# Transformer encoder block with two attention branches and a mixture-of-experts layer

A Trainium2 kernel in Tile, and a series of changes to it. Each change is traced through the code, then its result is given.

The kernel normalises 1024 tokens and projects them on PE, with operands split into high and low F32R parts. Branch A runs eight heads over all keys. Branch B runs eight heads over keys of the same residue modulo 4 and over a local window. `attend` is a generator that traces a front (scores and weights) for each step and a back (values) `ahead` steps later, with preparation of later heads in between. Python loops interleave these generators with the projections, and then an output projection and routed experts follow. Tile derives the semaphores from the traced accesses and hands PSUM banks and SBUF slots out by tag.

## The inputs

The reference program's inputs, by name, type and shape:

~~~text
x: float32 [1, 1024, 1024]
norm1_g: float32 [1, 1024]
w_in: float32 [1, 1024, 2304]
q_norm_g: float32 [1, 64]
k_norm_g: float32 [1, 64]
out_norm_a_g: float32 [1, 512]
out_norm_b_g: float32 [1, 512]
w_out: float32 [1, 1024, 1024]
norm2_g: float32 [1, 1024]
router_group_w: float32 [1, 1024, 4]
router_group_b: float32 [1, 4]
router_expert_w: float32 [1, 1024, 32]
router_expert_b: float32 [1, 32]
w_gate: float32 [1, 32, 1024, 512]
w_up: float32 [1, 32, 1024, 512]
w_down: float32 [1, 32, 512, 1024]
final_norm_g: float32 [1024]
~~~

## The kernel

This version passes the check below. Parts that the changes do not touch are left out, as marked.

~~~python
import math
from contextlib import ExitStack
import itertools
import numpy as np
import concourse.bass as bass
import concourse.tile as tile
from concourse import mybir
from concourse.bass import ds
from concourse._compat import with_exitstack
F32 = mybir.dt.float32
F32R = mybir.dt.float32r
BF = mybir.dt.bfloat16
I32 = mybir.dt.int32
U32 = mybir.dt.uint32
AF = mybir.ActivationFunctionType
OP = mybir.AluOpType
AX = mybir.AxisListType
P = 128
S = 1024
D = 1024
NT = S // P
HD = 64
NE = 32
FE = 512
EPS = 1e-6
NEG = -1e30
FAR = 1 << 20
RATE = 2.3
NX = 3
LATE = 1
IDLE = 3
SH_P, SH_P2, SH_S2 = 0.3, 0.2, 0.9
JV = 6
WH, WL, RB = 3, 3, 6
MID = 2
RATE_O = 1.0
RA = 1
RC = 21
KR = 5
ON_G = (0, 3)
PAT = (0, 1, 0, 1, 1, 1, 1, 1)
PATL = (0, 2, 2, 2, 0, 0, 0, 0)
MAXC = 1024
def _window(j):
    return min(max(128 * j - 64, 0), S - 256)
def _tables():
    p = np.arange(P)
    tok = 128 * np.arange(NT)[None, :] + p[:, None]
    def inv_freq(dim):
        e = np.arange(0, dim, 2, dtype=np.float32) / np.float32(dim)
        return np.float32(1.0) / np.power(10000.0, e.astype(np.float64)).astype(np.float32)
    def rot(ang):
        c, s = np.cos(ang.astype(np.float64)), np.sin(ang.astype(np.float64))
        return np.concatenate([c, c, -s, s], -1).astype(np.float32)
    fa, fb = inv_freq(32), inv_freq(64)
    row, col = (tok // 64).astype(np.float32), (tok % 64).astype(np.float32)
    tab_a = rot(np.concatenate([row[..., None] * fa, col[..., None] * fa], -1))
    tab_b = rot(tok.astype(np.float32)[..., None] * fb)
    def add(mult):
        return np.where(mult == 2, 8 * math.log(2.0), np.where(mult == 1, 0.0, NEG)).astype(np.float32)
    q = np.arange(256)
    cls = []
    for t in range(2):
        k = 128 * t + p
        near = np.abs(k[:, None] - q[None, :]) <= 64
        same = (k[:, None] - q[None, :]) % 4 == 0
        cls.append(add(near.astype(int) + same))
    band = []
    for j in (0, 1, 1, 7):
        near = np.abs((128 * j + p)[:, None] - (_window(j) + q)[None, :]) <= 64
        band.append(add(near.astype(int)))
    masks = np.stack(cls + band, 1)
    eye = np.eye(P, dtype=np.float32)
    tri = (p[:, None] < p[None, :]).astype(np.float32)
    small = np.zeros((P, 64), np.float32)
    small[:, 0:32] = np.arange(32)
    small[:, 32] = 128.0 * (1 + p // 32)
# ... lines 78 to 83 left out
    mats = np.concatenate([eye, tri, small, slots], 1)
    back = (p[None, None, :] == 4 * (p % 32)[:, None, None] + np.arange(4)[None, :, None]).astype(np.float32)
    return {"tab_a": tab_a, "tab_b": tab_b, "masks": masks.astype(np.float32), "mats": mats, "back": back}
def _dram(t, offset, ap):
    return bass.AP(tensor=t.tensor, offset=t.offset + offset, ap=ap)
def _all(t, n, offset=0):
    return _dram(t, offset, [[0, P], [1, n]])
def _tokens(t, j):
    return t[0, P * j:P * j + P]
@with_exitstack
def tile_encoder(ctx, tc, I, out):
    nc = tc.nc
    V, A, G, T = nc.vector, nc.scalar, nc.gpsimd, nc.tensor
    def act(o, i, f=AF.Copy, **kw):
        A.activation(o, i, f, **kw)
    def rstd(o, ss, n):
        G.tensor_scalar(o, ss, 1.0 / n, EPS, op0=OP.mult, op1=OP.add)
        return G.tensor_tensor(o, o, small[:, 36:36 + o.shape[1]], op=OP.pow).ins
    def split(hi, lo, src, eng=None):
        act(hi, src)
        (eng or V).tensor_tensor(lo, src, hi, op=OP.subtract)
    const = ctx.enter_context(tc.tile_pool(name="const", bufs=1))
    dram = ctx.enter_context(tc.tile_pool(name="dram", bufs=1, space=bass.MemoryType.DRAM))
    psum = {}
    def banks_for(stack, **bufs):
        psum.clear()
        pool = stack.enter_context(tc.tile_pool(name="psum", bufs=1, space=bass.MemoryType.PSUM))
        for tag, n in bufs.items():
            psum[tag] = (pool, n)
    turn = itertools.cycle(("i0", "i1"))
    names = {}
    def bank(tag, shape, dt=F32, name=None):
        tag = next(turn) if tag == "ip" else names.get(tag, tag)
        pool, n = psum[tag]
        return pool.tile(shape, dt, tag=tag, name=name or f"ps_{tag}", bufs=n)
    mats = const.tile([P, 448], F32, name="mats")
    A.dma_start(mats, I["mats"])
    eye, tri, small, slots = mats[:, 0:128], mats[:, 128:256], mats[:, 256:320], mats[:, 320:448]
    eyer = const.tile([P, P], F32R, name="eyer")
    V.tensor_copy(eyer, eye)
    trib = const.tile([P, P], BF, name="trib")
    V.tensor_copy(trib, tri)
    oneb = const.tile([P, P], BF, name="oneb")
    V.memset(oneb, 1.0)
    bq_d = dram.tile([8, P, NT, 3 * HD], F32, name="bq_d")
    bk_d = dram.tile([8, P, NT, 2 * HD], F32, name="bk_d")
    bv_d = dram.tile([2, S, 512], F32, name="bv_d")
    xn_d = dram.tile([S, D], F32, name="xn_d")
    y_d = dram.tile([S, D], F32, name="y_d")
    slot_d = [dram.tile([MAXC * NE, 2], I32, name=f"slot_d{i}") for i in range(4)]
    more_d = dram.tile([256, 4], I32, name="more_d")
    count = const.tile([1, 1], I32, name="count")
    proj = ctx.enter_context(tc.tile_pool(name="proj", bufs=1))
    q_a = proj.tile([P, NT, 512], F32, name="q_a")
# ... lines 138 to 141 left out
    inp = inx.enter_context(tc.tile_pool(name="inp", bufs=1, side="right"))
    inp2 = inx.enter_context(tc.tile_pool(name="inp2", bufs=3, side="right"))
    u_hi = [inp.tile([P, 8, P], F32R, name=f"uh{j}") for j in range(NT)]
    u_lo = [inp.tile([P, 8, P], F32R, name=f"ul{j}") for j in range(NT)]
    tab_b = inp.tile([P, NT, 128], F32, name="tab_b")
    tab_q = inp.tile([P, NT, 128], F32, name="tab_q")
    kst = att.enter_context(tc.tile_pool(name="kst", bufs=2))
# ... lines 149 to 152 left out
    def load_chunk(n):
        w_raw[n] = []
        for kk in range(4):
            raw = inp2.tile([P, 2, 256], F32, name="raw", bufs=5)
            nc.sync.dma_start(raw, _dram(I["w_in"], kk * 256 * 2304 + chunks[n][2],
                                         [[2304, P], [P * 2304, 2], [1, 256]]))
            w_raw[n].append(raw)
    def split_chunk(n):
        w_in[n] = []
        for kk in range(4):
            wh = inp2.tile([P, 2, 256], F32R, name="wih", bufs=6)
            wl = inp2.tile([P, 2, 256], F32R, name="wil", bufs=6)
            split(wh, wl, w_raw[n][kk])
            w_in[n].append((wh, wl))
    def rotary(q, tab, tmp):
        heads = q.shape[2]
        t = tmp.rearrange("p (j h a d) -> p j h a d", j=2, a=2, d=32)[:, :, :heads]
        for j in range(2):
            qv = q[:, j].rearrange("p h (a d) -> p h a d", a=2)
            for a in range(2):
                s = tab[:, j, None, 64 + 32 * a:96 + 32 * a].to_broadcast([P, heads, 32])
                V.tensor_tensor(t[:, j, :, a], qv[:, :, 1 - a], s, op=OP.mult)
        for j in range(2):
            c = tab[:, j, None, 0:64].to_broadcast([P, heads, HD])
            V.tensor_tensor(q[:, j], q[:, j], c, op=OP.mult)
            V.tensor_tensor(q[:, j], q[:, j], t[:, j].rearrange("p h a d -> p h (a d)"), op=OP.add)
    def norm_rotary(q, tab):
        heads = q.shape[2]
        tmp = inp2.tile([P, 512], F32, name="rot", bufs=1)
        t = tmp.rearrange("p (j h d) -> p j h d", j=2, d=HD)[:, :, :heads]
        r = inp2.tile([P, 2, 8], F32, name="rq")
# ... lines 184 to 191 left out
    def job(n, jp):
        ps = bank("ip", [P, 2, 256])
        for k in range(8):
            wh, wl = (w[:, k % 2] for w in w_in[n][k // 2])
            for jj in range(2):
                j = 2 * jp + jj
                T.matmul(ps[:, jj], u_hi[j][:, k], wh, start=(k == 0 and jj == 0), stop=False, skip_group_check=True)
                T.matmul(ps[:, jj], u_hi[j][:, k], wl, start=False, stop=False, skip_group_check=True)
                T.matmul(ps[:, jj], u_lo[j][:, k], wh, start=False, stop=(k == 7), skip_group_check=True)
            yield
        what, c0, _ = chunks[n]
# ... lines 203 to 209 left out
        else:
            t = inp2.tile([P, 2, 256], F32, name="stage", bufs=2)
            act(t, ps)
            if what < 2:
                tmp = inp2.tile([P, 512], F32, name="rot", bufs=1)
                rotary(t.rearrange("p j (h d) -> p j h d", d=HD), tab_b[:, js], tmp)
            th = inp2.tile([P, 2, 256], F32R, name="sth", bufs=1)
            tl = t.bitcast(F32R)
            split(th, tl, t)
            if what == 2:
                for part, src in enumerate((th, tl)):
                    nc.sync.dma_start(bv_d[part, 256 * jp:256 * jp + 256, c0:c0 + 256].rearrange("(j p) c -> p j c", p=P),
                                      src.bitcast(F32))
            else:
                for part, src in enumerate((th, th, tl) if what == 0 else (tl, th)):
                    to = (bq_d, bk_d)[what][c0 // 64:c0 // 64 + 4, :, js, HD * part:HD * part + HD]
                    for jj in range(2):
                        nc.sync.dma_start(to[:, :, jj].rearrange("h p d -> p h d"),
                                          src[:, jj].bitcast(F32).rearrange("p (h d) -> p h d", d=HD))
        yield
    def run(g):
        for _ in g:
            pass
    def flipped(dst, src, rows):
        for b in range(2):
            ps = bank("x", [P, 4, P], F32R)
            for i in range(4):
                T.transpose(ps[:rows, i], src[:, 4 * b + i], eyer)
            act(dst[:rows, 512 * b:512 * b + 512].rearrange("p (j i) -> p j i", j=4), ps[:rows])
            yield
    def keys(src, kst, tmp):
        st = tmp.tile([P, NT, 2, HD], F32R, name="k_st", bufs=1)
        split(st[:, :, 0], st[:, :, 1], src)
        k2 = kst.tile([P, S], F32R, name="k2")
        k1 = kst.tile([66, S], F32R, name="k1")
        with tc.issue_after(rows_x[NT - 1][2]):
            G.memset(k1[64:66].bitcast(F32), 1.0)
        yield from flipped(k2, st.rearrange("p j a d -> p j (a d)"), P)
        act(k1[0:64], k2[0:64])
        yield
        return k2, k1
    def queries(src, qst):
        qh = qst.tile([P, NT, 2, HD], F32R, name="q_st", bufs=1)
        ql = qst.tile([P, NT, 66], F32R, name="ql_st")
        act(qh, src[:, :, None, :].to_broadcast([P, NT, 2, HD]))
        V.tensor_tensor(ql[:, :, 0:64], src, qh[:, :, 0], op=OP.subtract)
        q2 = qst.tile([P, S], F32R, name="q2")
        yield from flipped(q2, qh.rearrange("p j a d -> p j (a d)"), P)
        return q2, ql
    def shifts(ql, m, qst):
        t = qst.tile([P, NT], F32, name="negm")
        V.tensor_scalar(t, m, -1.0, None, op0=OP.mult)
        V.tensor_copy(ql[:, :, 64], t)
        V.tensor_tensor(ql[:, :, 65], t, ql[:, :, 64], op=OP.subtract)
        q1 = qst.tile([66, S], F32R, name="q1")
        yield from flipped(q1, ql, 66)
        return q1
    first = ExitStack()
    f1 = first.enter_context(tc.tile_pool(name="f1", bufs=1))
    f2 = first.enter_context(tc.tile_pool(name="f2", bufs=2))
    tab_k = f1.tile([P, NT, 128], F32, name="tab_k")
    kv_a = f1.tile([P, NT, 256], F32, name="kv_a")
    g1 = f1.tile([P, D], F32, name="g1")
    rows_x = {}
    def first_sums(j):
        x = f2.tile([P, D], F32, name="x", bufs=3)
        nc.sync.dma_start(x, _tokens(I["x"], j))
        ss = f2.tile([P, 2], F32, name="ss", bufs=3)
        junk = f2.tile([P, D], BF, name="junk", bufs=1)
        act(junk, x, AF.Square, accum_out=ss[:, 0:1])
        rows_x[j] = x, ss, rstd(ss[:, 1:2], ss[:, 0:1], D)
# ... lines 281 to 285 left out
    gq = f1.tile([P, 4, HD], F32, name="gq")
# ... lines 287 to 289 left out
    for j in range(NT):
# ... lines 291 to 295 left out
        u = f2.tile([P, D], F32, name="u")
# ... lines 297 to 302 left out
        if j == 1:
            split_chunk(0)
            with tc.issue_after(rows_x[2][2]):
                for n in range(2):
                    for a in range(2):
# ... lines 308 to 310 left out
        if j % 2:
            run(job(0, j // 2))
    load_chunk(1)
    split_chunk(1)
    init = f1.tile([P, NE * MAXC // P, 2], I32, name="init")
    with tc.issue_after(rows_x[NT - 1][2]):
        G.memset(init, 0)
        G.iota(init[:, :, 0], pattern=[[1, NE * MAXC // P]], base=FAR, channel_multiplier=NE * MAXC // P)
# ... lines 319 to 321 left out
    def prepare_keys():
        for g in range(2):
            k2, k1 = yield from keys(kv_a[:, :, 64 * g:64 * g + 64], kst, f1)
            v = kst.tile([P, NT, P], F32R, name="v_st")
            split(v[:, :, 0:64], v[:, :, 64:128], kv_a[:, :, 128 + 64 * g:192 + 64 * g])
            kv[g] = k2, k1, v
            yield
    todo = prepare_keys()
    for jp in range(4):
        run(job(1, jp))
        for _ in range(2):
            next(todo, None)
    run(todo)
    first.close()
    def rest_of_projection():
        for n in range(2, 9):
            if n not in w_raw:
                load_chunk(n)
            split_chunk(n)
            if n + 1 < 9:
                load_chunk(n + 1)
            for jp in range(4):
                yield from job(n, jp)
    part = {"pl": SH_P, "s": 1.0}
    owed = {"pl": 0.0, "s": 0.0}
    def engine(what):
        owed[what] += part[what]
        if owed[what] < 0.999:
            return V
        owed[what] -= 1
        return G
    def weights(p, s, pp):
        ph = pp.tile([P, 512], F32R, name="ph", bufs=3)
        pl = pp.tile([P, 512], F32R, name="pl", bufs=3)
        act(p, s, AF.Exp, scale=0.125)
        act(ph, p)
        engine("pl").tensor_tensor(pl, p, ph, op=OP.subtract)
        return ph, pl
    def attend(n, stages, steps, ahead, pace):
        state, at = {}, {}
        def stage(k, h):
            state[h] = yield from stages[k](h, state.get(h))
        def advance(g, times):
            for _ in range(times):
                if next(g, g) is g:
                    return False
            return True
        d = len(stages)
        for h in range(d):
            for k in range(d - h):
                yield from stage(k, h)
        waiting = []
        for h in range(n):
            coming = [stage(d - 1 - a, h + 1 + a) for a in range(d) if h + 1 + a < n]
            for front, back in steps(h, state.pop(h)):
                front()
                waiting.append(back)
                if len(waiting) > ahead:
                    waiting.pop(0)()
                for _ in range(pace):
                    if coming:
                        g = coming.pop(0)
                        if advance(g, 1):
                            coming.append(g)
                yield
            for g in coming:
                yield from g
        for back in waiting:
            back()
    qst = att.enter_context(tc.tile_pool(name="qst", bufs=2))
    pp = att.enter_context(tc.tile_pool(name="pp", bufs=2))
    onef = const.tile([P, 2], F32, name="onef")
    V.memset(onef, 1.0)
    eye2 = const.tile([P, HD], F32, name="eye2")
    V.tensor_tensor(eye2, eye[:, 0:64], eye[:, 64:128], op=OP.add)
    def prepare_a(h, _):
        k2, k1, v = kv[h // 4]
        q2, ql = yield from queries(q_a[:, :, 64 * h:64 * h + 64], qst)
        m2 = qst.tile([P, NT, 2], F32, name="m2")
# ... lines 401 to 406 left out
        m = qst.tile([P, NT], F32, name="m")
# ... lines 408 to 410 left out
    def steps_a(h, state):
# ... lines 412 to 414 left out
        for b in range(2):
            qs = slice(512 * b, 512 * b + 512)
            st = {}
            def front(kt, qs=qs, st=st):
                ks = slice(128 * kt, 128 * kt + 128)
                ps = bank("b", [P, 512])
                T.matmul(ps, k2[:, ks], q2[:, qs], start=True, stop=False)
                T.matmul(ps, k1[:, ks], q1[:, qs], start=False, stop=True)
                p = pp.tile([P, 512], F32, name="p", bufs=3)
                st[kt] = weights(p, ps, pp)
                if kt == 0:
                    st["p"] = p
                elif kt == 1:
                    st["s"] = pp.tile([P, 512], F32, name="psum")
                    engine("s").tensor_tensor(st["s"], st["p"], p, op=OP.add)
                else:
                    engine("s").tensor_tensor(st["s"], st["s"], p, op=OP.add)
            def back(kt, b=b, st=st):
# ... lines 433 to 435 left out
                ph, pl = st[kt]
                T.matmul(po, v[:, kt], ph, start=(kt == 0), stop=False, skip_group_check=True)
                T.matmul(po[0:64], v[:, kt, 0:64], pl, start=False, stop=(kt == NT - 1), skip_group_check=True)
                if kt == NT - 1:
                    o = pp.tile([P, 512], F32, name="o", bufs=1)
# ... lines 441 to 445 left out
                    r = pp.tile([P, 4], F32, name="rden")
                    V.reciprocal(r, ps[:, :, 64])
                    V.tensor_tensor(q_a[:, 4 * b:4 * b + 4, 64 * h:64 * h + 64], ps[:, :, 0:64],
                                    r[:, :, None].to_broadcast([P, 4, HD]), op=OP.mult)
            todo += [(lambda kt=kt, f=front: f(kt), lambda kt=kt, f=back: f(kt)) for kt in range(NT)]
        return todo
    turns = attend(8, [prepare_a], steps_a, 2, 1)
    side = rest_of_projection()
    due = 0.0
    while side is not None:
        next(turns, None)
        due += RATE
        while due >= 1:
            due -= 1
            if next(side, side) is side:
                side = None
                break
    part.update(pl=SH_P2, s=SH_S2)
    inx.close()
    obp = ctx.enter_context(tc.tile_pool(name="obp", bufs=1, side="right"))
    o_b = [obp.tile([P, 2, 512], F32, name=f"o_b{i}") for i in range(4)]
    NQ = 3 * HD + 2
    sizes = [D] * 9 + [2 * NT * NQ, NT * NQ + 4 * P]
    keep = ExitStack()
    def spot(i):
        return tc.tile_pool(name=f"spot{i}", bufs=1, side="right")
    pools = [keep.enter_context(spot(i)) for i in range(len(sizes))]
    k_st, *pairs, q20 = [pools[i].tile([P, n], F32R, name=f"keep{i}") for i, n in enumerate(sizes[:-1])]
    q1b = pools[-1].tile([P, NT * NQ], F32R, name="q1b")
    back_m = pools[-1].tile([P, 4, P], F32, name="back")
# ... lines 476 to 483 left out
    mcon = attb.enter_context(tc.tile_pool(name="mcon", bufs=1, side="right"))
    qst2 = attb.enter_context(tc.tile_pool(name="qst2", bufs=2, side="right"))
    pp2 = attb.enter_context(tc.tile_pool(name="pp2", bufs=2, side="right"))
    masks = mcon.tile([P, 6, 256], F32, name="masks")
# ... lines 488 to 490 left out
    v_w = mcon.tile([P, NT, 129], F32R, name="v_w")
    v_c = mcon.tile([P, 4, 2, 129], F32R, name="v_c")
# ... lines 493 to 496 left out
    def load_v(h, what):
        for part in range(2 if h < 8 else 0):
            to, hs = slice(65 * part, 65 * part + 64), slice(64 * h, 64 * h + 64)
            if what == "w":
                nc.sync.dma_start(v_w[:, :, to].bitcast(F32), bv_d[part, :, hs].rearrange("(j p) c -> p j c", p=P))
            else:
                for c in range(4):
                    nc.sync.dma_start(v_c[:, c, :, to].bitcast(F32),
                                      bv_d[part, c::4, hs].rearrange("(t i) d -> i t d", t=2))
    def load_b(h):
        if h < 8:
            nc.sync.dma_start(k_st.bitcast(F32), bk_d[h])
            nc.sync.dma_start(q_st[h % 3][:, :, 0:192].bitcast(F32), bq_d[h])
    def prepare_b(h, _):
# ... lines 511 to 518 left out
        k2 = k2s[h % 3]
        yield from flipped(k2, k, P)
        q2 = q2s[h % 3]
        yield from flipped(q2, q[:, :, 0:128], P)
        load_b(h + 1)
        mc = qst2.tile([P, 4, 2], F32, name="mc", bufs=3)
        junk = qst2.tile([P, 256], F32, name="junk", bufs=1)
# ... lines 526 to 534 left out
    def finish_b(h, state):
# ... lines 536 to 539 left out
        mw = qst2.tile([P, NT], F32, name="mw")
        junk = qst2.tile([P, 256], F32, name="junk", bufs=1)
        mx = qst2.tile([P, 4, 4, 2], F32, name="mx")
# ... lines 543 to 547 left out
        m = qst2.tile([P, NT], F32, name="m")
        V.tensor_copy(m.rearrange("p (t i) -> p t i", t=2), pm.rearrange("p i t -> p t i"))
        yield
        for j0 in range(0, NT, 2):
# ... lines 552 to 555 left out
            for t in range(2):
                w = 0 if j0 + t == 0 else 3 if j0 + t == NT - 1 else 1
                V.tensor_tensor_reduce(junk, ps[:, t], mask_w[:, w], 1.0, NEG, op0=OP.add, op1=OP.max,
                                       accum_out=mw[:, j0 + t:j0 + t + 1])
            yield
        t = qst2.tile([P, NT], F32, name="negm")
# ... lines 562 to 565 left out
        q1 = qst2.tile([66, S], F32R, name="q1")
        yield from flipped(q1, q[:, :, 128:194], 66)
        return k2, k1, q2, q1
    def steps_b(h, state):
        k2, k1, q2, q1 = state
        st = {}
        def masked(ps, mask):
            p = pp2.tile([P, 512], F32, name="p", bufs=2)
            V.tensor_tensor(p, ps.rearrange("p a b -> p (a b)"), mask.rearrange("p a b -> p (a b)"), op=OP.add)
            act(p, p, AF.Exp, scale=0.125)
            ph = pp2.tile([P, 512], F32R, name="ph", bufs=3)
            act(ph, p)
            pl = pp2.tile([P, 512], F32R, name="pl", bufs=3)
            G.tensor_tensor(pl, p, ph, op=OP.subtract)
            return ph, pl
        def front_c(c):
            if c == 2:
                load_v(h, "w")
            ps = bank("b", [P, 2, 256])
            for t in range(2):
                ks = slice(512 * t + c, 512 * t + 512, 4)
                T.matmul(ps[:, t], k2[:, ks], q2[:, c::4], start=True, stop=False)
                T.matmul(ps[:, t], k1[:, ks], q1[:, c::4], start=False, stop=True)
            st["c", c] = masked(ps, mask_c)
        def back_c(c):
            if c == 0:
                st["o"] = pp2.tile([65, S], F32, name="ob", bufs=1)
            if c % 2 == 0:
                st["po"] = bank("ip", [P, 2, 256])
            po, cc = st["po"], c % 2
            ph, pl = st["c", c]
            for t in range(2):
                ts = slice(256 * t, 256 * t + 256)
                T.matmul(po[0:65, cc], v_c[:, c, t, 0:65], ph[:, ts], start=(cc == 0 and t == 0), stop=False,
                         skip_group_check=True)
                T.matmul(po[0:64, cc], v_c[:, c, t, 65:129], ph[:, ts], start=False, stop=False, skip_group_check=True)
                T.matmul(po[0:65, cc], v_c[:, c, t, 0:65], pl[:, ts], start=False, stop=(t == 1), skip_group_check=True)
            if cc:
                act(st["o"].rearrange("p (i c) -> p c i", c=4)[:, c - 1:c + 1], po[0:65])
        def front_w(j0):
            if j0 == NT - 2:
                load_v(h + 1, "c")
            ps = bank("b", [P, 2, 256])
            for t in range(2):
                j, w0 = j0 + t, _window(j0 + t)
                T.matmul(ps[:, t], k2[:, P * j:P * j + P], q2[:, w0:w0 + 256], start=True, stop=False)
                T.matmul(ps[:, t], k1[:, P * j:P * j + P], q1[:, w0:w0 + 256], start=False, stop=True)
            w = 0 if j0 == 0 else 2 if j0 == NT - 2 else 1
            st["w", j0] = masked(ps, mask_w[:, w:w + 2])
        def divided(b):
            ps, o = bank("ip", [P, 4, P]), st["o"]
            for i in range(4):
                T.transpose(ps[:, i, 0:65], o[:, 512 * b + P * i:512 * b + P * i + P], eye[0:65, 0:65])
            r = pp2.tile([P, 4], F32, name="rden")
            V.reciprocal(r, ps[:, :, 64])
            for i in range(2):
                V.tensor_tensor(o_b[2 * b + i][:, :, 64 * h:64 * h + 64], ps[:, 2 * i:2 * i + 2, 0:64],
                                           r[:, 2 * i:2 * i + 2, None].to_broadcast([P, 2, HD]), op=OP.mult)
        def back_w(j0):
            ph, pl = st["w", j0]
            o = st["o"]
            for t in range(2):
                j, w0 = j0 + t, _window(j0 + t)
                first, b0, nb = groups[j // 3]
                if j == first:
                    st["pw"] = bank("ip", [P, 512])
                po = st["pw"]
                end = j in (2, 5, 7)
                ts, os = slice(256 * t, 256 * t + 256), slice(w0 - b0, w0 - b0 + 256)
                T.matmul(po[0:65, os], v_w[:, j, 0:65], ph[:, ts], start=(j == first), stop=False, skip_group_check=True)
                T.matmul(po[0:64, os], v_w[:, j, 65:129], ph[:, ts], start=False, stop=False, skip_group_check=True)
                T.matmul(po[0:65, os], v_w[:, j, 0:65], pl[:, ts], start=False, stop=end, skip_group_check=True)
                if end:
                    V.tensor_tensor(o[:, b0:b0 + nb], o[:, b0:b0 + nb], po[0:65, 0:nb], op=OP.add)
            if j0 == NT - 2:
                for b in range(2):
                    divided(b)
        return [(lambda c=c: front_c(c), lambda c=c: back_c(c)) for c in range(4)] + \
            [(lambda j=j: front_w(j), lambda j=j: back_w(j)) for j in range(0, NT, 2)]
    side = attend(8, [prepare_b, finish_b], steps_b, 2, 3)
    for _ in turns:
        next(side, None)
    att.close()
    outb = ctx.enter_context(tc.tile_pool(name="outb", bufs=1))
    h_b = outb.tile([P, NT, 512], F32, name="h_b")
    wr = outb.tile([P, 8, 36], F32, name="wr")
    nc.sync.dma_start(wr[:, :, 0:4], I["router_group_w"][0].rearrange("(k p) n -> p k n", p=P))
    nc.sync.dma_start(wr[:, :, 4:36], I["router_expert_w"][0].rearrange("(k p) n -> p k n", p=P))
    gk = outb.tile([P, 8], F32, name="gk")
    nc.sync.dma_start(gk, I["norm2_g"][0].rearrange("(k p) -> p k", p=P))
    G.tensor_tensor(wr, wr, gk[:, :, None].to_broadcast([P, 8, 36]), op=OP.mult)
    br = outb.tile([P, 36], F32, name="br")
    nc.sync.dma_start(br[:, 0:4], _all(I["router_group_b"], 4))
    nc.sync.dma_start(br[:, 4:36], _all(I["router_expert_b"], 32))
    raw_a = ctx.enter_context(tc.tile_pool(name="raw_a", bufs=RA))
    wo = ExitStack()
    wop = wo.enter_context(tc.tile_pool(name="wo", bufs=4))
    wk = wo.enter_context(tc.tile_pool(name="wk", bufs=2))
    w_out, raws = [], {}
    wka = ExitStack()
    wk_a = wka.enter_context(tc.tile_pool(name="wk_a", bufs=2))
    g_o = [pool.tile([P, 512], F32, name=f"g_o{i}", bufs=1) for i, pool in enumerate((wk_a, wk))]
    def load_out(k, raw=None):
        raws[k] = raw if raw is not None else raw_a.tile([P, D], F32, name="raw")
        nc.sync.dma_start(raws[k], I["w_out"][0, P * k:P * k + P])
    def split_out(k, eng=None):
        wh = wop.tile([P, D], F32R, name="woh")
        wl = wop.tile([P, D], F32R, name="wol")
        split(wh, wl, raws[k], eng)
        w_out.append((wh, wl))
    def turned(o, i, tag):
        on = wk.tile([P, 512], F32, name="on", bufs=1)
        ss = wk.tile([P, 2], F32, name="ss2")
        act(on, o, AF.Square, accum_out=ss[:, 0:1])
        rstd(ss[:, 1:2], ss[:, 0:1], 512)
        final["on"] = V.scalar_tensor_tensor(on, o, ss[:, 1:2], g_o[i], op0=OP.mult, op1=OP.mult).ins
        o_hi = wk.tile([P, 4, P], F32R, name="o_hi")
        o_lo = wk.tile([P, 4, P], F32R, name="o_lo")
        ps = bank(tag, [P, 4, P])
        for k in range(4):
            T.transpose(ps[:, k], on[:, P * k:P * k + P], eye)
        split(o_hi, o_lo, ps)
        return o_hi, o_lo
    def half_product(i, o, ps, b):
        for k in range(4):
            wh, wl = w_out[4 * i + k]
            for n, (lhs, rhs) in enumerate(((o[0], wh), (o[0], wl), (o[1], wh))):
                T.matmul(ps, lhs[:, k], rhs[:, 512 * b:512 * b + 512], start=(k == 0 and n == 0),
                         stop=(k == 3 and n == 2))
            yield
    def first_half():
        for k in range(2):
            load_out(k)
        A.dma_start(g_o[0], _all(I["out_norm_a_g"], 512))
        A.dma_start(g_o[1], _all(I["out_norm_b_g"], 512))
        yield
        for k in range(4):
            split_out(k)
            if k < 3:
                load_out(2 + k)
            yield
        o = turned(q_a[:, 0], 0, "x")
        for j in range(NT):
            x = [wk_a.tile([P, 512], F32, name="x2") for _ in range(2)]
            for b in range(2):
                G.dma_start(x[b], _tokens(I["x"], j)[:, 512 * b:512 * b + 512])
            now = o
            if j + 1 < NT:
                o = turned(q_a[:, j + 1], 0, "x")
            yield
            for b, h in enumerate((q_a, h_b)):
                ps = bank("d", [P, 512])
                yield from half_product(0, now, ps, b)
                V.tensor_tensor(h[:, j], ps, x[b], op=OP.add)
        split_out(4)
        yield
    more, due = first_half(), 0.0
    for _ in side:
        due += RATE_O
        while due >= 1:
            due -= 1
            next(more, None)
    run(more)
    names.update(a="b", b="x", c="d", d="i1", s="i0")
    first_mixed = turned(o_b[0][:, 0], 1, "a")
    wka.close()
    attb.close()
    keep.close()
    nraw = [-1]
    freed = []
    for i in range(4):
        freed += [t[:, 2 * i:2 * i + 2] for t in (q_a, h_b)] + ([o_b[i]] if i else [])
    NU = RA + RC + len(freed) + RB
    def raw_unit():
        nraw[0] += 1
        n = nraw[0] % NU
        if n < RC:
            return raw_cs[n]
        if n < RC + 11:
            return freed[n - RC].rearrange("p a f -> p (a f)")
        if n < RC + RA + 11:
            return raw_a.tile([P, D], F32, name="raw")
        return raw_b.tile([P, D], F32, name="rawb")
    def load_unit(e, i, eng=nc.sync):
        raw = raw_unit()
        if i < 8:
            t, to = I[("w_gate", "w_up")[i % 2]][0], raw.rearrange("p (a f) -> p a f", a=2)
            rows = slice(P * (i // 2 * 2), P * (i // 2 * 2 + 2))
        else:
            t, to, rows = I["w_down"][0], raw, slice(P * (i - 8), P * (i - 7))
        if isinstance(e, int):
            t = t[e, rows]
        else:
            t = t[ds(e, 1), rows].rearrange("o r f -> (o r) f")
        eng.dma_start(to, t.rearrange("(a p) f -> p a f", p=P) if i < 8 else t)
        return raw
    order = []
    for e in range(NE + 1):
        for i in range(8):
            if e < NE:
                order.append((e, i))
            pat = PATL if e == NE - 1 else PAT
            for _ in range(pat[i]):
                k = sum(pat[:i]) + _
                if e and k >= 1 and k < 5:
                    order.append((e - 1, 7 + k))
    units = {}
    def load_until(n, eng=nc.sync):
        for e, i in order[len(units):n]:
            units[e, i] = load_unit(e, i, eng)
    early = {}
    for i, n in enumerate(sizes):
        pool = ctx.enter_context(spot(i))
        early[i] = [pool.tile([P, D], F32, name=f"unit{i}_{k}") for k in range(n // D)]
        if n % D:
            pool.tile([P, n % D], F32, name=f"rest{i}")
    early = [early[i][k] for i, k in ((9, 0), (0, 0), (1, 0), (2, 0), (9, 1), (9, 2), (3, 0), (4, 0), (5, 0), (10, 0),
                                      (10, 1), (6, 0), (7, 0), (8, 0))]
    lst = ctx.enter_context(tc.tile_pool(name="lst", bufs=1, side="right"))
    ents = lst.tile([P, 6 * NT], I32, name="ents")
    raw_c = ctx.enter_context(tc.tile_pool(name="raw_c", bufs=1, side="right"))
    raw_cs = early + [raw_c.tile([P, D], F32, name=f"rawc{i}") for i in range(RC - len(early))]
    for k in range(5, 8):
        load_out(k, raw_cs[k - 5])
    with tc.issue_after(final["on"]):
        for k in range(5, 8):
            split_out(k)
    with tc.tile_pool(name="rt", bufs=1, side="right") as rt, \
            tc.tile_pool(name="wo2", bufs=2, side="right") as wo2:
        g2 = rt.tile([P, D], F32, name="g2")
        G.dma_start(g2, _all(I["norm2_g"], D))
        cum = rt.tile([P, NE], BF, name="cum")
# ... lines 798 to 800 left out
        def mixed(j):
            tiles[j] = turned(o_b[j // 2][:, j % 2], 1, "a")
        def projected(j, b):
            o = tiles[j]
            h = (q_a[:, j], h_b[:, j])
            if b == 0:
                news[j] = wo2.tile([P, 8], F32, name="ss3"), wo2.tile([P, D], F32, name="xn")
            ss, xn = news[j]
            bs = slice(512 * b, 512 * b + 512)
            ps = bank("b", [P, 512])
            run(half_product(1, o, ps, b))
            V.tensor_tensor(h[b], ps, h[b], op=OP.add)
            act(xn[:, bs], h[b], AF.Square, accum_out=ss[:, 4 + b:5 + b])
# ... lines 814 to 817 left out
            for b in range(2):
                bs = slice(512 * b, 512 * b + 512)
                V.scalar_tensor_tensor(xn[:, bs], h[b], ss[:, 7:8], g2[:, bs], op0=OP.mult, op1=OP.mult)
            stores.append(nc.sync.dma_start(xn_d[P * j:P * j + P], xn).ins)
            for b in range(2):
                nc.sync.dma_start(y_d[P * j:P * j + P, 512 * b:512 * b + 512], h[b])
        def routed(j):
            h = (q_a[:, j], h_b[:, j])
            xt = wo2.tile([P, 8, P], F32, name="xt", bufs=1)
# ... lines 827 to 836 left out
            lg = wo2.tile([P, 4 + 4 + 32], F32, name="lg")
# ... lines 838 to 840 left out
            top = wo2.tile([P, 8], F32, name="top")
            at = wo2.tile([P, 8], U32, name="at")
            V.max(top, lg[:, 0:8])
            V.max_index(at, top, lg[:, 0:8])
            r = wo2.tile([P, 16], F32, name="r")
            e4 = wo2.tile([P, 8], F32, name="e4")
# ... lines 847 to 850 left out
            le = wo2.tile([P, 4, 8], F32, name="le")
# ... lines 852 to 854 left out
            top2 = wo2.tile([P, 8], F32, name="top2")
            at2 = wo2.tile([P, 8], U32, name="at2")
# ... lines 857 to 859 left out
            oh = wo2.tile([P, 2, NE], F32, name="oh")
            for k in range(2):
                V.tensor_scalar(oh[:, k], iota, r[:, 4 + k:5 + k], None, op0=OP.is_equal)
            ob = wo2.tile([P, NE], BF, name="ohb")
# ... lines 864 to 878 left out
            for k in range(2):
                tmp = wo2.tile([P, NE], F32, name="tmp")
                V.scalar_tensor_tensor(tmp, pc, 1.0, oh[:, k], op0=OP.mult, op1=OP.mult,
                                       accum_out=r[:, 12 + k:13 + k])
                put = wo2.tile([P, P], F32, name="put")
                (V if j >= JV else G).tensor_scalar(put, slots, r[:, 12 + k:13 + k], None, op0=OP.is_equal)
                what = wo2.tile([P, 2, NE], F32, name="what")
# ... lines 886 to 898 left out
        def listed(j):
            ent, idx = tiles[j]
            for k in range(2):
                G.indirect_dma_start(out=slot_d[2 * (j % 2) + k][:, :],
                                     out_offset=bass.IndirectOffsetOnAxis(ap=idx[:, k:k + 1], axis=0),
                                     in_=ent[:, k], in_offset=None)
# ... lines 905 to 938 left out
        raw_b = ctx.enter_context(tc.tile_pool(name="raw_b", bufs=RB))
# ... lines 940 to 943 left out
        rows = lst.tile([P, NE], I32, name="rows")
        gate = lst.tile([P, NE], F32, name="gate")
        V.tensor_scalar(rows, first_at[:, 0:NE], -1.0, float(S), op0=OP.mult, op1=OP.add)
        V.tensor_copy(gate, first_at[:, NE:2 * NE])
        cum4 = lst.tile([P, 4, NE], BF, name="cum4")
# ... lines 949 to 953 left out
    ex = moe.enter_context(tc.tile_pool(name="ex", bufs=2))
    wpart = moe.enter_context(tc.tile_pool(name="wpart", bufs=WH))
    def list_blocks():
        pn = bank("a", [P, 8])
        T.matmul(pn[:, 0:1], cum4.rearrange("p a b -> p (a b)"), oneb[:, 0:1], start=True, stop=True)
        full = lst.tile([P, 2], F32, name="full")
        fullb = lst.tile([P, 2], BF, name="fullb")
        n1 = lst.tile([P, 1], F32, name="n1")
# ... lines 962 to 970 left out
        mrow = lst.tile([P, 2], F32, name="mrow")
        far = lst.tile([P, 1], F32, name="far")
        V.tensor_scalar(far, small[:, 35:36], float(FAR), None, op0=OP.add)
        V.scalar_tensor_tensor(mrow, full, 0.0, far.to_broadcast([P, 2]), op0=OP.is_equal, op1=OP.mult)
        mi = lst.tile([P, 2], I32, name="mi")
        V.tensor_tensor(mi, mrow, pn[:, 0:2], op=OP.add)
        ment = lst.tile([P, 2, 4], I32, name="ment")
# ... lines 978 to 983 left out
    def merged(t, n):
        rows = ex.tile([P, n], I32, name="rows", bufs=1)
        gate = ex.tile([P, n], F32, name="gate", bufs=1)
        V.tensor_reduce(rows, t.rearrange("p t n f -> p n f t")[:, :, 0], axis=AX.X, op=OP.min)
        V.tensor_reduce(gate, t.bitcast(F32).rearrange("p t n f -> p n f t")[:, :, 1], axis=AX.X, op=OP.max)
        return rows, gate
    def load_rows(rows):
        gathers.append(G.indirect_dma_start(out=x_g, out_offset=None, in_=xn_d[:, :],
                                            in_offset=bass.IndirectOffsetOnAxis(ap=rows, axis=0),
                                            bounds_check=S - 1, oob_is_err=False).ins)
        return x_g
    def parts(raw):
        wh = wpart.tile([P, D], F32R, name="wh")
        wl = wpart.tile([P, D], F32R, name="wl", bufs=WL)
        split(wh, wl, raw)
        return wh, wl
    def rows_in(xg):
        st = {"g": bank("b", [P, 512]), "u": bank("c", [P, 512])}
        for b in range(2):
            st["x", b] = bank("a", [P, 4, P])
            for k in range(4):
                T.transpose(st["x", b][:, k], xg[:, (4 * b + k) * P:(4 * b + k + 1) * P], eye)
        return st
    def rows_split(st, b):
        st[b] = [ex.tile([P, 4, P], F32R, name=f"x_{n}{b}", bufs=1) for n in ("hi", "lo")]
        split(*st[b], st["x", b])
    def gate_up(st, u):
        for n in range(8):
            wh, wl = parts(u[n])
            x_hi, x_lo = st[n // 4]
            for i, (lhs, rhs) in enumerate(((x_hi, wh), (x_lo, wh), (x_hi, wl))):
                for a in range(2):
                    k = 2 * (n // 2) + a
                    T.matmul(st["gu"[n % 2]], lhs[:, k % 4], rhs[:, 512 * a:512 * a + 512],
                             start=(k == 0 and i == 0), stop=(k == 7 and i == 2))
            yield
    def hidden(st):
        sg = ex.tile([P, FE], F32, name="sg", bufs=1)
        act(sg, st["g"], AF.Silu)
        V.tensor_tensor(sg, sg, st["u"], op=OP.mult)
        return sg
    def down(sg, rows, gate, u, last=None):
# ... lines 1026 to 1028 left out
        h_hi = ex.tile([P, 4, P], F32R, name="h_hi", bufs=1)
        h_lo = ex.tile([P, 4, P], F32R, name="h_lo", bufs=1)
# ... lines 1031 to 1043 left out
        y = ex.tile([P, D], F32, name="y", bufs=1)
# ... lines 1045 to 1047 left out
        yield
    def add_rows(rows, y):
        final["y"] = G.indirect_dma_start(
            out=y_d[:, :], out_offset=bass.IndirectOffsetOnAxis(ap=rows, axis=0),
            in_=y, in_offset=None, bounds_check=S - 1, oob_is_err=False, compute_op=OP.add).ins
    def norm_sum(j, ya):
        act(junk, ya, AF.Square, accum_out=ss4[:, j, 0:1])
        rstd(ss4[:, j, 2:3], ss4[:, j, 0:1], D)
    def norm_out(j, ya, eng):
        if eng is G:
            act(ya, ya, scale=ss4[:, j, 2:3])
            G.tensor_tensor(ya, ya, gf, op=OP.mult)
        else:
            V.scalar_tensor_tensor(ya, ya, ss4[:, j, 2:3], gf, op0=OP.mult, op1=OP.mult)
        nc.sync.dma_start(_tokens(out, j), ya)
    with tc.manual_schedule(engines={mybir.EngineType.PE}):
# ... lines 1064 to 1096 left out
        put, y_hi = [wpart.tile([P, D], F32R, name="wh") for _ in range(2)]
        y_lo = wpart.tile([P, D], F32R, name="wl", bufs=WL)
# ... lines 1099 to 1107 left out
        def summed(j):
            for b in range(2):
                bs = slice(512 * b, 512 * b + 512)
                ps = bank("bc"[b], [P, 512])
                for i, t in enumerate((y_hi, y_lo)):
                    T.matmul(ps, put[:, P * j:P * j + P], t[:, bs], start=(i == 0), stop=(i == 1))
                V.tensor_tensor(yas[j][:, bs], ps, yas[j][:, bs], op=OP.add)
# ... lines 1115 to 1121 left out
    with tc.For_i(0, n, 1) as i:
        at = ex.tile([1, 4], I32, name="at")
# ... lines 1124 to 1130 left out
        some = ex.tile([P, 4, 1, 2], I32, name="some", bufs=1)
# ... lines 1132 to 1140 left out
        y = ex.tile([P, D], F32, name="y", bufs=1)
# ... lines 1142 to 1150 left out
_INS = ["x", "norm1_g", "w_in", "q_norm_g", "k_norm_g", "out_norm_a_g", "out_norm_b_g", "w_out", "norm2_g",
        "router_group_w", "router_group_b", "router_expert_w", "router_expert_b", "w_gate", "w_up", "w_down",
        "final_norm_g"]
def kernel(**inputs):
# ... lines 1155 to 1159 left out
    I = {}
    feed = {}
    for n, a in arrays.items():
        feed[f"in_{n}"] = a
        I[n] = nc.dram_tensor(f"in_{n}", a.shape, mybir.dt.from_np(a.dtype), kind="ExternalInput").ap()
    out = nc.dram_tensor("out", (1, S, D), F32, kind="ExternalOutput").ap()
# ... lines 1166 to 1170 left out
~~~

## The check

Each version is built for the chip and then run in the instruction-level simulator with its race detector on. The run must end, and the outputs must be finite and agree with the reference within bounds. A version can fail by a data race (a PSUM bank conflict among them), a semaphore race, a deadlock, NaN or inf, wrong values, a read of memory that it has not written, or a refusal by the build. The simulator fills memory that was never written with NaN and refuses most reads of bytes that still belong to an earlier tile. Tile gives a tile its slot at its first write; tiles of one tag take their slots in the order in which the code first writes them, while other ready work may be reordered; a deadlock over slots is found when the kernel is built.

## Change 1, to the kernel above

~~~diff
--- before.py
+++ after.py
@@ -642,7 +642,7 @@
                     divided(b)
         return [(lambda c=c: front_c(c), lambda c=c: back_c(c)) for c in range(4)] + \
             [(lambda j=j: front_w(j), lambda j=j: back_w(j)) for j in range(0, NT, 2)]
-    side = attend(8, [prepare_b, finish_b], steps_b, 2, 3)
+    side = attend(8, [prepare_b, finish_b], steps_b, 3, 3)
     for _ in turns:
         next(side, None)
     att.close()
~~~

The change raises the `ahead` argument of the `attend` call for `steps_b` from 2 to 3, so each back runs one step later behind its front. Two things are to be checked: whether the three slots each of `ph` and `pl` suffice for the blocks now pending, and whether every `back_w` of a head is traced before `load_v` refills `v_w` for the next head.

`masked` takes `ph` and `pl` with `bufs=3`. With `ahead` at 3 a back is popped once `waiting` holds four, so at step 3 the front's `ph` is a fourth tile and waits for the first one's release. Its last reader is `back_c(0)`, whose matmuls need `v_c`, their own `ph` and `pl` and an `ip` bank, and nothing from front 3. The loops that advance `side` are plain, so PE may take that ready work first. Three slots cost a stall here, not a deadlock.

A head has eight steps, four `c` and four `w`, and head h starts at step 8h. `load_v(h, "w")` is traced in `front_c(2)`, step 8h + 2, before that step's pop. The backs popped by then reach step 8h + 1 - 3 = 8h - 2, which is `back_w(4)` of head h - 1. `back_w(6)` of that head is still in `waiting`.

Tile orders accesses as traced, so the DMA fills the single `v_w` first. `back_w(6)` then multiplies head h - 1's weights for j = 6 and 7 by head h's values. Heads 0 to 6 come out wrong for queries from 704 up.

Verdict: it gives wrong values.

Result: the version gave wrong values.

~~~text
output 0 (1, 1024, 1024): relative error 4.096e-01 (under 2e-2 is asked for); farthest at (0, 1018, 590): -7.311830997467041 for 5.327998638153076
~~~

## Change 2, to the kernel above

~~~diff
--- before.py
+++ after.py
@@ -720,12 +720,13 @@
         split_out(4)
         yield
     more, due = first_half(), 0.0
-    for _ in side:
-        due += RATE_O
-        while due >= 1:
-            due -= 1
-            next(more, None)
-    run(more)
+    with tc.manual_schedule(engines={mybir.EngineType.PE}):
+        for _ in side:
+            due += RATE_O / 5
+            while due >= 1:
+                due -= 1
+                next(more, None)
+        run(more)
     names.update(a="b", b="x", c="d", d="i1", s="i0")
     first_mixed = turned(o_b[0][:, 0], 1, "a")
     wka.close()
~~~

The change wraps the loop that interleaves `side` with `first_half` in `tc.manual_schedule` for PE and advances `more` at `RATE_O / 5` per yield, leaving the remainder to `run(more)`. Two things are to be checked: whether traced PE order lets each `x`, `d` and `ip` bank be freed by earlier work, and whether the `woh`, `wol` and `o_hi` slots free up without needing a later PE instruction.

`flipped` takes an `x` bank, traces four transposes and the `act` that empties it, and only then yields. `turned`, which never yields, does so with four transposes and `split`. `half_product` keeps a `d` bank over four yields and 12 matmuls, but `first_half` is one generator, and its `V.tensor_tensor` on that bank is traced before it takes the next. Backs leave `waiting` in order: the `act` in `back_c(1)` empties what `back_c(0)` opened, each `pw` is read by the add at j = 2, 5 or 7, and `divided` follows the last add. Each of these banks is emptied by work that depends only on PE instructions already traced.

`wop` has four slots per name. `split_out(0)` to `split_out(3)` fill them, and `split_out(4)` needs slot 0, whose readers are the `half_product(0, ...)` matmuls of all eight j, traced before it. `o_hi` has two slots: `turned` for j + 2 stands in iteration j + 1, after the products of j.

`RATE_O / 5` only traces the steps of `more` later, the remainder in `run(more)`, which ends before `names.update` and the pool closings. A `b` bank of a front is emptied by the add in `masked`, and the `ph` and `pl` that follow need the slots of three steps earlier, whose back was popped at the step before. No wait in the printed lines points forward in PE order.

Verdict: it passes the check.

Result: the version passed the check.

## Change 3, to the kernel above

~~~diff
--- before.py
+++ after.py
@@ -68,7 +68,7 @@
     band = []
     for j in (0, 1, 1, 7):
         near = np.abs((128 * j + p)[:, None] - (_window(j) + q)[None, :]) <= 64
-        band.append(add(near.astype(int)))
+        band.append(add(near.astype(int)).reshape(P, 64, 4).transpose(0, 2, 1).reshape(P, 256))
     masks = np.stack(cls + band, 1)
     eye = np.eye(P, dtype=np.float32)
     tri = (p[:, None] < p[None, :]).astype(np.float32)
@@ -230,7 +230,11 @@
     def run(g):
         for _ in g:
             pass
-    def flipped(dst, src, rows):
+    def by_class(t):
+        return t.rearrange("p (i c) -> p c i", c=4)
+    def classes(t):
+        return t.rearrange("p (c i) -> p c i", c=4)
+    def flipped(dst, src, rows, classed=False):
         for b in range(2):
             ps = bank("x", [P, 4, P], F32R)
             for i in range(4):
~~~

The change stores the four `band` masks with their 256 columns grouped by residue modulo 4, defines `by_class` and `classes`, and gives `flipped` a `classed` parameter. Two things are to be checked: whether each `mask_w` column meets the score column that it belongs to in `finish_b` and `front_w`, and whether `flipped` writes `dst` in the column order that its readers index.

`.reshape(P, 64, 4).transpose(0, 2, 1).reshape(P, 256)` moves a band column 4i + c to 64c + i. Column x of a plane now belongs to query offset 4(x mod 64) + x // 64. In `front_w` column x of `ps[:, t]` comes from column w0 + x of `q2`, and `masked` adds the plane column for column; `finish_b` likewise adds `mask_w[:, w]` to `ps[:, t]` by position. In `front_w` the two agree only if `q2` holds its queries regrouped in the same way.

`flipped` transposes tile 4b + i into `ps[:rows, i]` and still writes `dst[:rows, 512 * b:512 * b + 512]` with "p (j i) -> p j i", so `dst` column n is token n. The body does not use `classed`, and `flipped(q2, q[:, :, 0:128], P)` does not pass it. Readers such as `q2[:, c::4]` index by token, so this place holds.

The masks therefore miss their queries. For j = 0, w0 = 0 and x = 64 the score is of query 64 and the mask of query 1: key 100, only 36 away, receives `NEG` and weight 0. At x = 128 the mask is that of query 2, so key 10, 118 away from query 128, is admitted. The window softmax sums the wrong keys into finite, wrong outputs.

Verdict: it gives wrong values.

Result: the version gave wrong values.

~~~text
output 0 (1, 1024, 1024): relative error 6.507e-01 (under 2e-2 is asked for); farthest at (0, 419, 835): -5.725109577178955 for 6.979130744934082
~~~
